# A change to a kernel

A Trainium2 kernel in raw Bass. Each change is traced through the code before it is run; then its result is given, and at the end why.

## The inputs

From the reference program:

~~~python
D_MODEL = 1024
BATCH = 1
SEQ = 1024
DEPTH = 1
DEC_BATCH = 8
DEC_SEQ = 4
PAST_LEN = 2048
PAGE_SIZE = 128
DH = 64
NSA_H = 8
NSA_KVH = 2
NSA_R = NSA_H // NSA_KVH
CMP_L = 32
CMP_S = 16
CMP_HID = 128
SEL_L = 64
SEL_N = 16
WIN = 512
SSD_H = 8
SSD_P = 64
SSD_INNER = SSD_H * SSD_P
SSD_G = 2
SSD_N = 64
SSD_CONV = 4
SSD_CONV_DIM = SSD_INNER + 2 * SSD_G * SSD_N
SSD_CHUNK = 128
DIL_PAIRS = ((128, 1), (512, 4), (2048, 16))
DIL_HG = 4
DIL_H = DIL_HG * len(DIL_PAIRS)
MEM_LEN = 256
MEM_H = 4
MEM_DH = 64
D_FF = 2816
FFN_CONV = 3
Q_BLOCK = 128
EPS = 1e-6
NEG = -1.0e30
FORCE_BONUS = 1.0e4
IN_SIZES = (NSA_H * DH, 6 * NSA_KVH * DH, 3 * NSA_H, SSD_INNER, SSD_CONV_DIM, SSD_H, 3 * DIL_H * DH, 3 * D_MODEL)
IN_COLS = sum(IN_SIZES)
kernel_name = 'hybrid_nsa_ssd_dilated_decoder_step'
~~~

The reference program's inputs, by name, type and shape:

~~~text
x_prompt: float32 [1, 1024, 1024]
x_sample: float32 [8, 4, 1024]
cache_nsa_kv: float32 [1, 160, 128, 4, 2, 64]
cache_nsa_win: float32 [1, 8, 512, 2, 2, 64]
state_ssm: float32 [1, 8, 8, 64, 64]
state_ssd_conv: float32 [1, 8, 3, 768]
cache_dil_w128: float32 [1, 8, 128, 2, 4, 64]
cache_dil_w512: float32 [1, 8, 512, 2, 4, 64]
cache_dil_w2048: float32 [1, 8, 2048, 2, 4, 64]
cache_mem_kv: float32 [1, 8, 256, 2, 4, 64]
state_ffn_conv: float32 [1, 8, 2, 5632]
page_table: int32 [8, 16]
mem_prompt: float32 [1, 256, 1024]
norm_g: float32 [1, 6, 1024]
w_in: float32 [1, 1024, 7968]
nsa_pe: float32 [1, 2, 32, 64]
nsa_cmp_w1: float32 [1, 2, 2048, 128]
nsa_cmp_w2: float32 [1, 2, 128, 64]
ssd_conv_w: float32 [1, 4, 768]
ssd_conv_b: float32 [1, 768]
ssd_dt_bias: float32 [1, 8]
ssd_a_log: float32 [1, 8]
ssd_d: float32 [1, 8]
ssd_norm_g: float32 [1, 512]
w_br_a: float32 [1, 512, 1024]
w_br_b: float32 [1, 512, 1024]
w_br_c: float32 [1, 256, 1024]
w_out: float32 [1, 1024, 1024]
mem_norm_g: float32 [1, 1024]
w_mq: float32 [1, 1024, 256]
w_mkv: float32 [1, 1024, 512]
w_mo: float32 [1, 256, 1024]
ffn_w_up: float32 [1, 1024, 5632]
ffn_conv_w: float32 [1, 3, 5632]
ffn_conv_b: float32 [1, 5632]
ffn_w_down: float32 [1, 2816, 1024]
~~~

## The kernel

This version passes the check below. Parts that the changes do not touch are left out, as marked.

~~~python
from contextlib import ExitStack
import numpy as np
import concourse.bass as bass
from concourse import mybir
F32 = mybir.dt.float32
I32 = mybir.dt.int32
ALU = mybir.AluOpType
ACT = mybir.ActivationFunctionType
AX = mybir.AxisListType
P = 128
D = 1024
DK = D // P
SEQ = 1024
PT = SEQ // P
# ... lines 15 to 22 left out
NSA_H, KVH, NSA_R = 8, 2, 4
# ... lines 24 to 27 left out
SIN = SH * SP
# ... lines 29 to 35 left out
FFK = DFF // P
EPS = 1e-6
# ... lines 38 to 50 left out
COLS = C_MG + 3 * D
O_A, O_B, O_C = 0, NSA_H * DH, NSA_H * DH + SIN
O_COLS = O_C + DG * DH
OK = O_COLS // P
DCOL = 2 * DH + 4
LATE = (512, 2048)
class Stage:
    used = []
    def __init__(self, nc, name):
        self.nc, self.name, self.stack, self.sems = nc, name, ExitStack(), []
    def __enter__(self):
        return self
    def __exit__(self, *exc):
        self.stack.close()
        Stage.used += self.sems
    def sb(self, name, shape, dt=F32):
        return self.stack.enter_context(self.nc.sbuf_tensor(f"{self.name}_{name}", shape, dt))
    def ps(self, name, shape):
        return self.stack.enter_context(self.nc.psum_tensor(f"{self.name}_{name}", shape, F32))
# ... lines 70 to 75 stand in the diff
        nc.release_semaphore(sem)
    Stage.used = []
def stand(eng, aside):
    eng.sem_inc(aside, 1)
def wide(ap, n):
    return ap.unsqueeze(2).broadcast_to([ap.shape[0], ap.shape[1], n])
class Lane:
    def __init__(self, steps, pe=None, act=None, dve=None, pool=None, sp=None):
        self.steps = steps
        self.pe, self.act, self.dve, self.pool, self.sp = pe, act, dve, pool, sp
def together(nc, *plan):
    order = sorted((start + (k + 0.5) * length / lane.steps, i)
                   for i, (lane, start, length) in enumerate(plan) for k in range(lane.steps))
    def turns(eng, programs, early=False):
        own = [program(eng) if program else iter(()) for program in programs]
        if early:
            for program in own:
                next(program, None)
        for _, i in order:
# ... lines 95 to 115 left out
class Dense:
    RING = 4
    def __init__(self, nc, st, u_T, ins, proj, graw, parts):
# ... lines 119 to 123 left out
        self.w_in = [st.sem("w0_in"), st.sem("w1_in")]
        self.product = st.sem("product")
        self.copied = [st.sem("copied_even"), st.sem("copied_odd")]
        self.stored = [st.sem(f"stored{i}") for i in range(self.RING)]
        self.w_k = ins["w_in"][0].rearrange("(k p) n -> p k n", p=P)
        self.w_gate = ins["w_in"][0, :, C_MG:COLS].rearrange("(k p) (b n) -> p k b n", p=P, b=3)
# ... lines 130 to 160 left out
    def load(self, sp, i):
        kind, a, n = self.parts[i]
        if kind == "proj":
            sp.dma_start(self.view(i), self.w_k[:, :, a:a + n]).then_inc(self.w_in[i % 2], 16)
        else:
            for x in range(2):
                m, b = divmod(a + x, 3)
                sp.dma_start(self.view(i)[:, :, x, :], self.w_gate[:, :, b, m * P:(m + 1) * P]).then_inc(self.w_in[i % 2], 16)
# ... lines 169 to 191 left out
    def lane(self, n_units, on_act=(0,), ready=None, settle=True, follows=False, followed=False, one_bank=False, turn=1):
# ... lines 193 to 197 left out
        def pe_program(pe):
            for u in range(lo, hi):
# ... lines 200 to 202 left out
                if j == 0:
                    pe.wait_ge(self.w_in[i % 2], self.landed[i])
# ... lines 205 to 226 left out
                mm.then_inc(self.product, 1)
                yield
        def copy_out(eng, copy, sides):
            for u in range(lo, hi):
                for _ in range(DK // turn - 1):
                    yield
                if u % 2 in sides:
                    rows, cols = self.shape(u)
                    eng.wait_ge(self.product, u + 1)
# ... lines 236 to 247 left out
        def sp_program(sp):
# ... lines 249 to 254 left out
            for u in range(lo, hi):
                for i in range(2, len(parts)):
                    if u in self.loaded_from[i]:
                        sp.wait_ge(self.product, self.over[i - 2])
# ... lines 259 to 269 left out
def front_lanes(nc, st, ins, outs, u_T, x_rows, ident, ident_in, copied):
    RING = 4
# ... lines 272 to 274 left out
    xt = st.sb("x", [P, RING, D])
    junk = st.sb("junk", [P, D])
    ss = st.sb("ss", [P, 4, 2])
# ... lines 278 to 281 left out
    rows = junk[:, :].rearrange("p (t c) -> p t c", c=cols)
    ps = st.ps("ps", [P, 4, P])
    gain_in, gain_turned, gain_ready = st.sem("gain_in"), st.sem("gain_turned"), st.sem("gain_ready")
    x_in, w_in = [st.sem(f"x_in{i}") for i in range(RING)], st.sem("w_in")
    squared, meaned, rooted, scaled = st.sem("squared"), st.sem("meaned"), st.sem("rooted"), st.sem("scaled")
    turned, product, kv_copied, stored = st.sem("turned"), st.sem("product"), st.sem("kv_copied"), st.sem("stored")
    tiles += [(t * P, P, ins["mem_prompt"][0, t * P:(t + 1) * P, :], m_T, 1) for t in range(MEM // P)]
    first, second = range(n), range(n, own)
    def pe_tiles(pe, ts):
        for t in ts:
            m = tiles[t][1]
            for j in range(2):
                pe.wait_ge(scaled, 2 * t + 2)
# ... lines 295 to 300 left out
    def pe_norm(pe):
        pe.wait_ge(ident_in, 16)
        pe.wait_ge(gain_in, 32)
# ... lines 304 to 308 left out
    def pe_memory(pe):
        yield from pe_tiles(pe, second)
        pe.wait_ge(w_in, 16)
        pe.wait_ge(copied, 2 * own)
        for t in range(MEM // P):
# ... lines 314 to 320 left out
            mm.then_inc(product, 1)
            yield
    def root(act, t):
        m, s = tiles[t][1], t % 2
        act.wait_ge(x_in[t % RING], 16 * (t // RING + 1))
        if t >= 1:
            act.wait_ge(squared, t)
        if t >= 2:
            act.wait_ge(scaled, 2 * (t - 1))
        act.activation(junk[0:m, :], xt[0:m, t % RING, :], ACT.Square, accum_out=ss[0:m, 0, s:s + 1]).then_inc(squared, 1)
        act.wait_ge(meaned, t + 1)
        act.activation(ss[0:m, 2, s:s + 1], ss[0:m, 1, s:s + 1], ACT.Sqrt).then_inc(rooted, 1)
    def load(eng, t):
        eng.dma_start(xt[0:tiles[t][1], t % RING, :], tiles[t][2]).then_inc(x_in[t % RING], 16)
    def act_tiles(act, ts):
        for t in ts:
# ... lines 337 to 339 left out
            if t + 1 < own:
                root(act, t + 1)
            yield
            yield
    def act_norm(act):
        root(act, 0)
        yield from act_tiles(act, first)
    def act_memory(act):
        act.dma_start(w[:, :, :], ins["w_mkv"][0].rearrange("(k p) n -> p k n", p=P)).then_inc(w_in, 16)
        yield from act_tiles(act, second)
    def scale(dve, t):
        m, s = tiles[t][1], t % 2
        dve.wait_ge(squared, t + 1)
        dve.tensor_scalar(ss[0:m, 1, s:s + 1], ss[0:m, 0, s:s + 1], 1.0 / D, EPS, ALU.mult, ALU.add).then_inc(meaned, 1)
        dve.wait_ge(rooted, t + 1)
        dve.reciprocal(ss[0:m, 3, s:s + 1], ss[0:m, 2, s:s + 1]).then_inc(scaled, 1)
        dve.wait_ge(scaled, 2 * t + 1)
        dve.tensor_scalar(xt[0:m, t % RING, :], xt[0:m, t % RING, :], ss[0:m, 3, s:s + 1], None, ALU.mult).then_inc(scaled, 1)
# ... lines 358 to 373 left out
    def dve_memory(dve):
        yield from dve_tiles(dve, second)
        for t in range(MEM // P):
            for k in range(DK - 1):
                yield
            dve.wait_ge(product, t + 1)
            dve.tensor_copy(rows[:, t, :], ps[:, :, :].rearrange("p a b -> p (a b)")[:, 0:cols]).then_inc(kv_copied, 1)
            yield
    def sp_norm(sp):
        load(sp, 0)
        sp.dma_start(ident[:, :], ins["k_ident"]).then_inc(ident_in, 16)
        sp.dma_start(grow[:, 0, :], ins["norm_g"][0, 0].rearrange("(k p) -> k p", p=P)).then_inc(gain_in, 16)
        sp.dma_start(grow[:, 1, :], ins["mem_norm_g"][0].rearrange("(k p) -> k p", p=P)).then_inc(gain_in, 16)
# ... lines 387 to 399 left out
def cache_moves(ins, proj, outs):
# ... lines 401 to 425 left out
    kept = []
    kept.append((outs["dil2048_prompt"][0, 0, 0:PAST - SEQ].rearrange("(p a) s h d -> p (a s h d)", p=P), ins["k_pad"]))
    for name, w in (("nsa_win", WIN), ("dil128", 128)):
# ... lines 429 to 432 left out
        for b in range(DB):
            kept.append((o[b, 0:(w - DT) * row].rearrange("(a c) -> a c", a=w - DT),
                         s[b, DT * row:w * row].rearrange("(a c) -> a c", a=w - DT)))
    return moves, kept
# ... lines 437 to 457 left out
def nsa_prompt_lane(nc, st, ins, proj, kc_T, vc, oa_T, ident, dense, raw, raw_in, raw_count):
    assert SEQ // SEL_L <= SEL_N and KVH == 2
    TC, TX = SEQ, SEQ + P
    WT = TX + NCMP_P
# ... lines 462 to 471 left out
    scaled = st.sb("scaled", [P, 2, KVH, WT])
# ... lines 473 to 485 left out
    topped, shifted, exped, inverted, weighted = (st.sem(x) for x in ("topped", "shifted", "exped", "inverted", "weighted"))
    turned, pv, out_made = st.sem("turned"), st.sem("pv"), st.sem("out_made")
    copied = [st.sem("copied_act"), st.sem("copied_dve")]
    tables, stored = st.sem("tables"), st.sem("stored")
# ... lines 490 to 541 left out
    def pe_program(pe):
# ... lines 543 to 567 left out
        def values(s, j):
            group, last = group0[s] + j, n_groups(s) - 1
            pe.wait_ge(copied[group % 2], group // 2 + 1)
            if j == 0 and s >= 1:
                pe.wait_ge(out_made, s)
            pairs = blocks(steps[s][1])[j]
            for at, (c, m, b, t) in enumerate(pairs):
                for g in range(KVH):
                    d = slice(g * DH, (g + 1) * DH)
                    mm = pe.matmul(O[d, :], vcs[0:m, d] if b is None else v[:, b, t, d],
                                   probs_T[0:m, group % 4, 2 * at + g, :],
                                   start=(j == 0 and at == 0), stop=(j == last and at == len(pairs) - 1))
            mm.then_inc(pv, 1)
# ... lines 581 to 591 left out
        for s in range(n):
            for x in range(2):
# ... lines 594 to 600 left out
                for j in half_of(n_groups(s), x):
                    values(s, j)
# ... lines 603 to 623 left out
    def act_program(act):
        def exp(s, br, heads=range(KVH)):
            i = steps[s][1]
            act.wait_ge(shifted, s + 1)
            for g in heads:
                x = probs[:, s % 3, g, first_col[br]:first_col[br] + width_of(i, br)]
                act.activation(x, x, ACT.Exp, scale=DH ** -0.5, bias=neg[:, s % 3, g, br:br + 1],
                               accum_out=sums[:, s % 3, g, br:br + 1]).then_inc(exped, 1)
# ... lines 632 to 766 left out
def dil_prompt_lane(nc, st, ins, proj, o_dil, od_T, ident):
    ROUNDS = [(g, pair) for g in (1, 2, 0) for pair in range(2)]
    NR = len(ROUNDS)
    TW = 3 * P
# ... lines 771 to 776 left out
    scaled = st.sb("scaled", [P, 4, TW])
# ... lines 778 to 789 left out
    tables, stored = st.sem("tables"), st.sem("stored")
    def folded(ap, d):
# ... lines 792 to 834 left out
    def pe_program(pe):
# ... lines 836 to 863 left out
        def values(s):
            n, t = divmod(s, PT)
            group, keys = turn_group[s], key_tiles(s)
            if t == 0:
                pe.wait_ge(v_in[n % 2], v_total[n])
            pe.wait_ge(copied[group % 2], group // 2 + 1)
            if s >= 2:
                pe.wait_ge(out_made, s - s % 2)
            for e, tile in enumerate(keys):
                for h in range(2):
                    d = slice(h * DH, (h + 1) * DH)
                    mm = pe.matmul(O[d, s % 2, :], v[:, n % 2, tile, d], probs_T[:, s % 4, 2 * e + h, :],
                                   start=(e == 0), stop=(e == len(keys) - 1))
            mm.then_inc(pv, 1)
# ... lines 878 to 908 left out
        group, (which, a) = prep_group[n, x], preps[x]
# ... lines 910 to 918 left out
    def act_program(act):
        def exp(s):
            n, t = divmod(s, PT)
            act.wait_ge(shifted, s // 2 + 1)
            for h in range(2):
                x = probs[:, s % 4, h, 0:len(key_tiles(s)) * P]
                act.activation(x, x, ACT.Exp, scale=DH ** -0.5, bias=stat[:, n % 2, t, h:h + 1],
                               accum_out=stat[:, n % 2, t, 2 + h:3 + h]).then_inc(exped, 1)
# ... lines 927 to 1089 left out
    stored = [st.sem("stored_k"), st.sem("stored_v")]
# ... lines 1091 to 1277 left out
def ssd(nc, ins, outs, proj, y_b, ident, beside):
# ... lines 1279 to 1282 left out
    with Stage(nc, "ssd") as st:
# ... lines 1284 to 1315 left out
        junk = st.sb("junk", [P, SIN])
        ss = st.sb("ss", [P, 4])
# ... lines 1318 to 1471 left out
        squared, meaned, rooted, normed = st.sem("squared"), st.sem("meaned"), st.sem("rooted"), st.sem("normed")
        stored = [st.sem("stored0"), st.sem("stored1")]
# ... lines 1474 to 1706 left out
        decayed, inverted = st.sem("decayed"), st.sem("inverted")
# ... lines 1708 to 1788 left out
def nsa_sample_lane(nc, st, ins, proj, kc_T, vc, o_cmp, o_sel, o_win, ident):
# ... lines 1790 to 1819 left out
    I = st.ps("I", [P, P])
# ... lines 1821 to 1829 left out
    stored = st.sem("stored")
# ... lines 1831 to 1979 left out
    def act_program(act):
        def exp(b, br):
            lo, hi = branch[br]
            act.wait_ge(shifted, b * 3 + br + 1)
            act.activation(sc[:, lo:hi], sc[:, lo:hi], ACT.Exp, bias=stat[:, 1, br:br + 1], scale=DH ** -0.5,
                           accum_out=stat[:, 2, br:br + 1]).then_inc(exped, 1)
# ... lines 1986 to 2020 left out
    def dve_program(dve):
# ... lines 2022 to 2025 left out
        for b in range(NB):
# ... lines 2027 to 2054 left out
            dve.reciprocal(stat[:, 3, 3:4], stat[:, 2, 0:1]).then_inc(p_cmp, 1)
# ... lines 2056 to 2089 left out
            link(dve.reciprocal(stat[:, 3, 1:3], stat[:, 2, 1:3]))
# ... lines 2091 to 2137 left out
def dil_sample_lanes(nc, st, ins, proj, o_dil, od_s, ident):
# ... lines 2139 to 2170 left out
    p_copied, rows_made, stored, used = (st.sem(x) for x in ("p_copied", "rows_made", "stored", "used"))
    SMALL = 3 + DB * DT
    B, PAIRS, STORES = 6, DB // 2, 4 + 2
    STEPS = B + PAIRS + 2
# ... lines 2175 to 2226 left out
    def keys_dve(dve):
        yield
        for x in range(NG * DB):
# ... lines 2230 to 2233 left out
            dve.tensor_reduce(s_T[:, g % 2, b * ROWS:(b + 1) * ROWS],
                              prod[:, x % 2].rearrange("p t (h d) -> p (t h) d", d=DH), AX.X, ALU.add).then_inc(reduced, 1)
            yield
    def values_sp(sp):
        load_small(sp, 0)
        yield
        for g in range(NG):
            for s in range(STEPS):
# ... lines 2242 to 2248 left out
                for y in range(g * DB + 2 * (s - B - 1) + VR, g * DB + 2 * (s - B) + VR):
                    if B < s <= B + PAIRS and y < NG * DB:
# ... lines 2251 to 2268 left out
    def pe_program(pe):
        for g in range(NG):
            n = segs(g)
            for s in range(STEPS):
# ... lines 2273 to 2281 left out
                elif B <= s < B + PAIRS:
# ... lines 2283 to 2299 left out
    def act_program(act):
        for g in range(NG):
            for s in range(STEPS):
                if s == 2:
                    act.wait_ge(shifted, g + 1)
                    act.activation(sc[:, :], sc[:, :], ACT.Exp, bias=stat[:, g % 2, 1:2], scale=DH ** -0.5,
                                   accum_out=stat[:, g % 2, 2:3]).then_inc(exped, 1)
                yield
    def dve_program(dve):
# ... lines 2309 to 2313 left out
        for g in range(NG):
            x = g % 2
            for s in range(STEPS):
                if s == 0:
# ... lines 2318 to 2321 left out
                    link(dve.tensor_reduce(sc[:, P:P + DT], own_p[:, :, :], AX.X, ALU.add))
                    link(dve.tensor_tensor(sc[:, P:P + DT], sc[:, P:P + DT], tab[:, x, P:P + DT], ALU.add))
                elif s == 1:
# ... lines 2325 to 2330 left out
                    link(dve.tensor_reduce(stat[:, x, 0:1], sc[:, :], AX.X, ALU.max))
                    dve.tensor_scalar(stat[:, x, 1:2], stat[:, x, 0:1], -(DH ** -0.5), None, ALU.mult).then_inc(shifted, 1)
                elif s == 3:
                    dve.wait_ge(exped, g + 1)
                    link(dve.reciprocal(stat[:, x, 3:4], stat[:, x, 2:3]))
# ... lines 2336 to 2350 left out
                elif s == B + PAIRS:
# ... lines 2352 to 2354 left out
                    dve.tensor_reduce(out[:, x], by_head[:, :, :, :].rearrange("r c h d -> r c d h"), AX.X, ALU.add).then_inc(rows_made, 1)
                yield
    return Lane(NG * DB + 1, None, None, keys_dve, keys_pool, keys_sp), Lane(NG * STEPS, pe_program, act_program, dve_program, values_pool, values_sp)
def branch_weights_lane(nc, st, proj, o_dil, lse, gates):
# ... lines 2359 to 2361 left out
    small_in, cleared, small, gated = st.sem("w_in"), st.sem("w_cleared"), st.sem("w_small"), st.sem("w_gated")
# ... lines 2363 to 2388 left out
    def dve_program(dve):
# ... lines 2390 to 2394 left out
        dve.tensor_reduce(top[:, :, :], over_g, AX.X, ALU.max).then_inc(small, 1)
# ... lines 2396 to 2399 left out
        dve.tensor_reduce(top[:, :, :], over_g, AX.X, ALU.add).then_inc(small, 1)
        dve.wait_ge(small, 6)
        dve.reciprocal(top[:, :, :], top[:, :, :]).then_inc(small, 1)
        dve.wait_ge(small, 7)
        dve.tensor_tensor(over_g, over_g, top[:, :, :].unsqueeze(3).broadcast_to([P, n, DG, NG]), ALU.mult).then_inc(small, 1)
        dve.reciprocal(sums, sums).then_inc(small, 1)
# ... lines 2406 to 2410 left out
def merge_branches(nc, ins, proj, graw, o_cmp, o_sel, o_win, oa_T, od_s, od_T, y_b, ident, lse, gates, o_T, mix_T, taps, w_out, w_out_in, early):
# ... lines 2412 to 2421 left out
    with Stage(nc, "mix") as st:
# ... lines 2423 to 2431 left out
        B = [st.ps(f"B{i}", [P, 512]) for i in range(BANKS)]
# ... lines 2433 to 2437 left out
        spread, weighed, totalled = st.sem("spread"), st.sem("weighed"), st.sem("totalled")
        turned, copied = st.sem("turned"), st.sem("copied")
        a_T_in, a_rows_in = st.sem("a_T_in"), st.sem("a_rows_in")
        w_in = [st.sem("w_in0"), st.sem("w_in1")]
# ... lines 2442 to 2447 left out
        def load_block(sp, m):
            s = m % 2
            for b, (lo, hi) in enumerate(ranges):
                if b == 0:
                    for g in range(KVH):
                        sp.dma_start(wb[g * DH:(g + 1) * DH, s, lo:hi, :], w_a[g, :, :, m * P:(m + 1) * P]).then_inc(w_in[s], 16)
                else:
                    sp.dma_start(wb[:, s, lo:hi, :], branches[b][:, :, m * P:(m + 1) * P]).then_inc(w_in[s], 16)
# ... lines 2456 to 2462 left out
        with nc.Block() as block:
            @block.sync
            def _(sp):
# ... lines 2466 to 2482 left out
                sp.wait_ge(totalled, 2 * len(HALVES))
# ... lines 2484 to 2493 left out
            def _(pe):
# ... lines 2495 to 2525 left out
                pe.wait_ge(totalled, 2 * len(HALVES))
                for m in range(DK):
                    s = m % 2
                    pe.wait_ge(w_in[s], 64 * (m // 2 + 1))
# ... lines 2530 to 2595 left out
            def _(pool):
                clear(nc, pool)
                def total(i):
                    pair, x = HALVES[i]
                    pool.wait_ge(weighed, NG * i + 2)
                    pool.tensor_tensor(parts_T[i][:, 0, :], parts_T[i][:, 0, :], parts_T[i][:, 1, :], ALU.add).then_inc(totalled, 1)
                    pool.wait_ge(weighed, NG * i + 3)
                    pool.wait_ge(totalled, 2 * i + 1)
                    pool.tensor_tensor(o_T[:, 8 + pair, x * half:(x + 1) * half], parts_T[i][:, 0, :], parts_T[i][:, 2, :],
                                       ALU.add).then_inc(totalled, 1)
# ... lines 2606 to 2617 left out
def project_down(nc, lhs_T, weight, gain_row, x_rows, out_rows, ident, rows_out):
    KH, HALF, C, PAIRS = FFK // 2, D // 2, D // 4, PT // 2
    SAMPLES = PT
    EARLY = 5
    ORDER = ([("P1", p) for p in range(PAIRS)] + [("P2", 0), ("P2", 1), ("P2", 2), ("samples", 0), ("P2", 3)]
             + [(m, p) for m in ("P5", "P3", "P6", "P4", "P7") for p in range(PAIRS)])
    OUTS_IN_ORDER = [SAMPLES] + list(range(PT))
    n = len(OUTS_IN_ORDER)
    def after(m, p=PAIRS - 1):
        return ORDER.index((m, p)) + 1
    with Stage(nc, "down") as st:
        gain = st.sb("gain", [P, D])
        gain_c = st.sb("gain_c", [P, C])
        top = st.sb("top", [P, PAIRS, 2, HALF])
        y_s = st.sb("y_s", [P, C])
        w = st.sb("w", [P, FFK, D])
        x_s = st.sb("x_s", [P, C])
        fold = st.sb("fold", [P, 4, NS])
        ss = st.sb("ss", [P, 4, n])
        X = [st.ps(f"X{p}", [P, HALF]) for p in range(PAIRS)]
        Y = [st.ps(f"Y{p}", [P, HALF]) for p in range(PAIRS)]
        gain_in, xs_in, xt_in, xb_in = st.sem("gain_in"), st.sem("xs_in"), st.sem("xt_in"), st.sem("xb_in")
        cuts = dict(B11=[0, 1, 3, 6, KH], B21=[KH, KH + 5, FFK], B12=[0, KH], B22=[KH, FFK])
        w_in = {(b, i): st.sem(f"{b}_in{i}") for b, ends in cuts.items() for i in range(len(ends) - 1)}
        product, folded, totalled = st.sem("product"), st.sem("folded"), st.sem("totalled")
        S_made, T_made = st.sem("S_made"), st.sem("T_made")
        held1, held5, held53, held4 = st.sem("held_P1"), st.sem("held_P5"), st.sem("held_P5_P3"), st.sem("held_P4")
# ... lines 2645 to 2650 stand in the diff
            i, j = int(name[1]) - 1, int(name[2]) - 1
            return w[:, KH * i + k0:KH * i + k1, HALF * j:HALF * (j + 1)]
        def A(name, k0=0, k1=KH, c0=0, c1=SEQ // 2):
            i, j = int(name[1]) - 1, int(name[2]) - 1
            return lhs_T[:, KH * j + k0:KH * j + k1, SEQ // 2 * i + c0:SEQ // 2 * i + c1]
        def later_bank(p):
            return Y[(first_y + p) % PAIRS]
        def quarters(ap):
            return ap.rearrange("p (a c) -> p a c", c=P)
        def kept(part, p):
            return A("A21", 4 * part, 4 * part + 4, P * p, P * (p + 1))
        def bottom(p):
            return w[:, 2 * p:2 * p + 2, HALF:D]
        junk = A("A21", KH - 2, KH)
        def x_of(t):
            p = t % PAIRS
            return A("A12", 2 * p, 2 * p + 2) if t < PAIRS else B("B22", 2 * p, 2 * p + 2)
        def y_of(t):
            return top[:, t] if t < PAIRS else bottom(t - PAIRS)
        def halves(rows):
            return rows.rearrange("t (a c) -> t a c", a=2)
        def chunks(rows):
            return rows.rearrange("t (c j) -> c t j", j=C)
        with nc.Block() as block:
            @block.sync
            def _(sp):
                for b, ends in cuts.items():
                    j = int(b[2]) - 1
                    for i in range(len(ends) - 1):
                        k = slice(ends[i], ends[i + 1])
                        sp.dma_start(w[:, k, HALF * j:HALF * (j + 1)], w_k[:, k, HALF * j:HALF * (j + 1)]).then_inc(w_in[b, i], 16)
                sp.dma_start(x_s[:, :], chunks(x_rows(SAMPLES))).then_inc(xs_in, 16)
                sp.wait_ge(rows_out, 32)
                for c in range(4):
                    sp.dma_start(gain_c[c * NS:(c + 1) * NS, :], gain_row[c * C:(c + 1) * C].partition_broadcast(NS)).then_inc(gain_in, 16)
                sp.dma_start(gain[:, :], gain_row.partition_broadcast(P)).then_inc(gain_in, 16)
                sp.wait_ge(added, 1)
                sp.dma_start(chunks(out_rows(SAMPLES)), y_s[:, :]).then_inc(stored, 16)
                sp.wait_ge(product, after("P3"))
                for t in range(PAIRS):
                    sp.dma_start(x_of(t), halves(x_rows(t))).then_inc(xt_in, 16)
# ... lines 2692 to 2701 stand in the diff
                    for k in range(KH):
                        mm = pe.matmul(bank[:, :], lhs[:, k, P * p:P * (p + 1)], rhs[:, k, :], start=(start and k == 0), stop=(k == KH - 1), skip_group_check=not start)
                    mm.then_inc(product, 1)
                for i in range(len(cuts["B11"]) - 1):
                    pe.wait_ge(w_in["B11", i], 16)
                    for k in range(cuts["B11"][i], cuts["B11"][i + 1]):
                        for p in range(PAIRS):
                            mm = pe.matmul(X[p][:, :], A("A11")[:, k, P * p:P * (p + 1)], B("B11")[:, k, :], start=(k == 0), stop=(k == KH - 1))
                            if k == KH - 1:
                                mm.then_inc(product, 1)
                for i in range(len(cuts["B21"]) - 1):
                    pe.wait_ge(w_in["B21", i], 16)
                for p in range(3):
                    half_product(Y[p], A("A12"), B("B21"), p, True)
                pe.wait_ge(w_in["B12", 0], 16)
                pe.wait_ge(w_in["B22", 0], 16)
                for k in range(FFK):
                    for c in range(4):
                        mm = pe.matmul(sample_bank[c * NS:(c + 1) * NS, 0:C], lhs_T[:, k, SEQ:TOK], w[:, k, c * C:(c + 1) * C],
                                       start=(k == 0), stop=(k == FFK - 1))
                mm.then_inc(product, 1)
                pe.wait_ge(c11, 1)
                half_product(Y[0], A("A12"), B("B21"), 3, True)
                pe.wait_ge(folded, 4)
                pe.wait_ge(squared, 1)
                pe.matmul(sample_bank[:, C:C + 1], fold[:, :, :].rearrange("p c t -> p (c t)"), ss[:, 0, 0:1], start=True, stop=True).then_inc(totalled, 1)
                pe.wait_ge(S_made, 2)
                pe.wait_ge(T_made, 2)
                for p in range(PAIRS):
                    if later_bank(p) is sample_bank:
                        pe.wait_ge(scaled, 1)
                    else:
                        pe.wait_ge(c11, p + 2 if p < 2 else PAIRS)
                    half_product(later_bank(p), A("A21"), B("B12"), p, True)
                pe.wait_ge(S_made, 6)
                for p in range(PAIRS):
                    pe.wait_ge(held5, p + 1)
                    half_product(later_bank(p), A("A12"), B("B22"), p, False)
                pe.wait_ge(T_made, 4)
                for p in range(PAIRS):
                    pe.wait_ge(held1, p + 1)
                    half_product(X[p], A("A11"), B("B12"), p, False)
                pe.wait_ge(T_made, 8)
                for p in range(PAIRS):
                    pe.wait_ge(held53, p + 1)
                    half_product(later_bank(p), A("A22"), B("B21"), p, True)
                pe.wait_ge(S_made, 8)
                for p in range(PAIRS):
                    pe.wait_ge(c12, p + 1)
                    half_product(X[p], A("A11"), B("B11"), p, False)
            @block.scalar
            def _(act):
                def root(i):
                    act.wait_ge(meaned, i + 1)
                    act.activation(ss[:, 2, i:i + 1], ss[:, 1, i:i + 1], ACT.Sqrt).then_inc(rooted, 1)
                def square(i, made, count):
                    act.wait_ge(made, count)
                    act.activation(junk, y_of(i - 1), ACT.Square, accum_out=ss[:, 0, i:i + 1]).then_inc(squared, 1)
                    root(i)
                act.wait_ge(rows_out, 32)
                for p in range(PAIRS):
                    act.wait_ge(product, after("P1", p))
                    act.copy(top[:, p, 0, :], X[p][:, :]).then_inc(held1, 1)
                act.wait_ge(product, after("samples", 0))
                act.activation(y_s[:, :], sample_bank[:, 0:C], ACT.Square, accum_out=ss[:, 0, 0:1]).then_inc(squared, 1)
                root(0)
                act.wait_ge(S_made, 4)
                for p in range(PAIRS):
                    act.wait_ge(product, after("P5", p))
                    act.copy(kept(0, p), quarters(later_bank(p)[:, :])).then_inc(held5, 1)
                for p in range(PAIRS):
                    act.wait_ge(product, after("P3", p))
                    act.copy(kept(1, p), quarters(later_bank(p)[:, :])).then_inc(held53, 1)
                for p in range(PAIRS):
                    if p >= 1:
                        act.wait_ge(squared, 1 + p)
                    square(1 + p, c12, p + 1)
# ... lines 2779 to 2787 stand in the diff
                    for k0, k1 in ((0, EARLY), (EARLY, KH)):
                        dve.tensor_tensor(out[:, k0:k1, :], a[:, k0:k1, :], b[:, k0:k1, :], op).then_inc(made, 1)
                def corner(p):
                    dve.wait_ge(held1, p + 1)
                    dve.wait_ge(product, after("P2", p))
                    y = Y[0] if p == 3 else Y[p]
                    dve.tensor_tensor(top[:, p, 0, :], top[:, p, 0, :], y[:, :], ALU.add).then_inc(c11, 1)
                def scale(i, total, out, src, gains):
                    dve.tensor_scalar(ss[:, 1, i:i + 1], total, 1.0 / D, EPS, ALU.mult, ALU.add).then_inc(meaned, 1)
                    dve.wait_ge(rooted, i + 1)
                    dve.reciprocal(ss[:, 3, i:i + 1], ss[:, 2, i:i + 1]).then_inc(inverted, 1)
                    dve.wait_ge(inverted, i + 1)
                    dve.scalar_tensor_tensor(out, src, ss[:, 3, i:i + 1], gains, ALU.mult, ALU.mult).then_inc(scaled, 1)
                def finish(t):
                    dve.wait_ge(squared, t + 2)
                    scale(t + 1, ss[:, 0, t + 1:t + 2], y_of(t), y_of(t), gain[:, :].rearrange("p (a c) -> p a c", a=2))
                dve.tensor_tensor(fold[:, 0, :], ident[:, 0:NS], ident[:, NS:2 * NS], ALU.add).then_inc(folded, 1)
                for c in (2, 3):
                    dve.wait_ge(folded, c - 1)
                    dve.tensor_tensor(fold[:, 0, :], fold[:, 0, :], ident[:, c * NS:(c + 1) * NS], ALU.add).then_inc(folded, 1)
                dve.wait_ge(folded, 3)
                dve.tensor_copy(fold[:, 1:4, :], fold[:, 0, :].unsqueeze(1).broadcast_to([P, 3, NS])).then_inc(folded, 1)
                two(A("A21"), A("A21"), A("A22"), ALU.add, S_made)
                dve.wait_ge(S_made, 2)
                dve.wait_ge(product, after("P1"))
                two(A("A11"), A("A21"), A("A11"), ALU.subtract, S_made)
                for p in range(3):
                    corner(p)
                dve.wait_ge(product, after("samples", 0))
                two(B("B12"), B("B12"), B("B11"), ALU.subtract, T_made)
                corner(3)
                dve.wait_ge(totalled, 1)
                dve.wait_ge(gain_in, 80)
                scale(0, sample_bank[:, C:C + 1], y_s[:, :], sample_bank[:, 0:C], gain_c[:, :])
                dve.wait_ge(S_made, 4)
                two(A("A12"), A("A12"), A("A11"), ALU.subtract, S_made)
                dve.wait_ge(T_made, 2)
                dve.wait_ge(product, after("P5"))
                two(B("B12"), B("B22"), B("B12"), ALU.subtract, T_made)
                dve.wait_ge(T_made, 4)
                two(B("B11"), B("B12"), B("B11"), ALU.subtract, T_made)
                two(B("B21"), B("B21"), B("B12"), ALU.subtract, T_made)
                for p in range(PAIRS):
                    dve.wait_ge(held53, p + 1)
                    dve.wait_ge(product, after("P6", p))
                    dve.tensor_tensor(quarters(top[:, p, 1, :]), kept(1, p), quarters(X[p][:, :]), ALU.add).then_inc(c12, 1)
                    if p == PAIRS - 1:
# ... lines 2835 to 2857 stand in the diff
def past_rows(g_T):
    return g_T[:, FFK - 1, TOK - PAST_GROUPS * P:TOK].rearrange("p (g c) -> p g c", c=P)
def load_past(eng, ins, g_T, sem):
    src = ins["state_ffn_conv"][0].rearrange("b r (n c) -> (b r) n c", c=P)
    for b in range(PAST_BLOCKS):
        groups = len(range(b, 2 * FFK, PAST_BLOCKS))
        eng.dma_start(past_rows(g_T)[b * PAST_ROWS:(b + 1) * PAST_ROWS, 0:groups], src[:, b::PAST_BLOCKS, :]).then_inc(sem, 16)
def load_up(eng, ins, w, w_in, m, slot):
    w_up = ins["ffn_w_up"][0].rearrange("(k p) (a n) -> p k a n", p=P, a=2)
    for a in range(2):
        eng.dma_start(w[:, slot, :, a, :], w_up[:, :, a, bass.ds(m * P, P)]).then_inc(w_in[slot], 16)
def ffn_up(nc, ins, outs, u_T, g_T, w, w_in, taps, past, ident, moved, rows_out):
    quarter, half = TOK // 4, TOK // 2
    KH = DK // 2
    K = 3
    pad = K - 1
    seg = DT + pad
    s0 = pad + SEQ
    width = s0 + DB * seg
    conv = width - pad
# ... lines 2878 to 2880 left out
    ORDER = [(p, x) for p in ("P1", "P2", "P6", "P7", "P5", "P3", "P4") for x in range(2)]
# ... lines 2882 to 2885 left out
    RING = 7
    TURNS = NB // 2 - 1
    def after(p, x):
        return NP + ORDER.index((p, x)) + 1
    with Stage(nc, "ffn") as st:
# ... lines 2891 to 2894 left out
        kept = st.sb("kept", [P, 2, 2, quarter])
# ... lines 2896 to 2900 left out
        product, st_copied = st.sem("product"), st.sem("state_copied")
        T_made, S_made = st.sem("T_made"), st.sem("S_made")
# ... lines 2903 to 2913 left out
        def added(it, slot, name):
# ... lines 2915 to 2927 left out
        def n_of(it, slot, per, add=0):
            return it * (2 * per) + (per * slot + add)
        with nc.Block() as block:
            @block.sync
            def _(sp):
                with sp.Fori(0, NB // 2 - 1) as it:
                    for slot in range(2):
                        sp.wait_ge(product, n_of(it, slot, NP, 2 * NP))
                        load_up(sp, ins, w, w_in, it * 2 + 2 + slot, slot)
# ... lines 2937 to 2940 left out
            def _(pe):
                last_reader = dict(P2="C11", P6="U", P5="V", P7="W", P3="C12", P4="C21")
                operands = dict(P1=(lambda slot: A(slot, 0, 0), lambda x: B(0, 0, x)), P2=(lambda slot: A(slot, 0, 1), lambda x: B(1, 0, x)),
                                P6=(lambda slot: S[:, 0], lambda x: t_of(1, x)), P7=(lambda slot: S[:, 1], lambda x: B(0, 1, x)),
# ... lines 2945 to 2947 left out
                inputs_made = dict(P6=(2, 4), P7=(5, 6), P4=(7, 8))
                def block_products(it, slot):
                    pe.wait_ge(w_in[slot], it * 32 + 32)
                    for i, (p, x) in enumerate(ORDER):
# ... lines 2952 to 2954 left out
                        else:
                            name = f"{last_reader[q]} {'s' if q == 'P3' and y == 1 else y}"
                            pe.wait_ge(summed, added(it, slot, name) - (NA if i < RING else 0))
                        if p in weights_made:
                            pe.wait_ge(S_made, n_of(it, slot, 4, weights_made[p]))
                        if p in inputs_made:
                            pe.wait_ge(T_made, inputs_made[p][x])
# ... lines 2962 to 2965 left out
                        mm.then_inc(product, 1)
                pe.sem_inc(product, NP)
# ... lines 2968 to 2981 left out
            def _(act):
                def hold(it, slot):
                    act.wait_ge(summed, added(it, slot, "C12 s") - NA)
                    for x in range(2):
                        act.wait_ge(product, n_of(it, slot, NP, after("P1", x)))
                        act.copy(kept[:, 0, x, :], bank("P1", x)[:, 0:quarter]).then_inc(held, 1)
# ... lines 2988 to 3008 left out
            def _(dve):
# ... lines 3010 to 3015 left out
                def made(it, slot, p, x):
                    dve.wait_ge(product, n_of(it, slot, NP, after(p, x)))
                def first_sums(it, slot):
                    dve.wait_ge(packed, n_of(it, slot, 2, 2))
                    for x in range(2):
# ... lines 3021 to 3023 left out
                        add(h[:, slot, 0, at:at + quarter], kept[:, 0, x, :], bank("P2", x)[:, 0:quarter])
                    for x in range(2):
                        made(it, slot, "P6", x)
                        add(kept[:, 1, x, :], kept[:, 0, x, :], bank("P6", x)[:, 0:quarter])
                def second_half(it, slot, a, p):
                    row = h[:, slot, a, :]
                    for x in range(2):
                        made(it, slot, p, x)
                        at, n = pad + half + quarter * x, quarter if x == 0 else cut
                        add(row[:, at:at + n], kept[:, 0, x, 0:n], bank(p, x)[:, 0:n])
                    add(segments(row)[:, :, pad:seg], kept[:, 0, 1, cut:quarter].rearrange("p (b t) -> p b t", t=DT),
                        bank(p, 1)[:, cut:quarter].rearrange("p (b t) -> p b t", t=DT))
                def second_sums(it, slot):
                    for x in range(2):
                        made(it, slot, "P5", x)
                        dve.wait_ge(summed, added(it, slot, f"U {x}"))
                        add(kept[:, 0, x, :], kept[:, 1, x, :], bank("P5", x)[:, 0:quarter])
                    dve.wait_ge(summed, added(it, slot, "V 1"))
                    second_half(it, slot, 1, "P7")
                    for x in range(2):
                        add(kept[:, 1, x, :], kept[:, 1, x, :], bank("P7", x)[:, 0:quarter])
                    second_half(it, slot, 0, "P3")
                    for x in range(2):
                        made(it, slot, "P4", x)
                        dve.wait_ge(summed, added(it, slot, f"W {x}"))
                        at = pad + quarter * x
                        add(h[:, slot, 1, at:at + quarter], kept[:, 1, x, :], bank("P4", x)[:, 0:quarter])
                def convolve(it, slot, a):
                    row, out = h[:, slot, a, :], c[:, a, 0:conv]
                    base = 12 + 3 * a
                    if a == 0:
# ... lines 3055 to 3058 left out
                        dve.wait_ge(summed, added(it, slot, "C21 1"))
# ... lines 3060 to 3082 left out
                for x in range(2):
                    dve.tensor_tensor(t_of(0, x), B(0, 1, x), B(0, 0, x), ALU.subtract).then_inc(T_made, 1)
                    dve.wait_ge(T_made, 2 * x + 1)
                    dve.tensor_tensor(t_of(1, x), B(1, 1, x), t_of(0, x), ALU.subtract).then_inc(T_made, 1)
                for x in range(2):
                    dve.tensor_tensor(B(0, 1, x), B(1, 1, x), B(0, 1, x), ALU.subtract).then_inc(T_made, 1)
                dve.wait_ge(T_made, 4)
                for x in range(2):
                    dve.tensor_tensor(t_of(2, x), B(1, 0, x), t_of(1, x), ALU.subtract).then_inc(T_made, 1)
# ... lines 3092 to 3103 left out
            def _(pool):
                clear(nc, pool)
                def weights(it, slot):
                    pool.wait_ge(w_in[slot], it * 32 + 32)
                    pool.wait_ge(product, n_of(it, slot, NP, after("P3", 1) - NP))
                    n = n_of(it, slot, 4)
                    pool.tensor_tensor(S[:, 1], A(slot, 0, 0), A(slot, 1, 0), ALU.subtract).then_inc(S_made, 1)
                    pool.tensor_tensor(A(slot, 1, 0), A(slot, 1, 0), A(slot, 1, 1), ALU.add).then_inc(S_made, 1)
                    pool.wait_ge(S_made, n + 2)
                    pool.tensor_tensor(S[:, 0], A(slot, 1, 0), A(slot, 0, 0), ALU.subtract).then_inc(S_made, 1)
                    pool.wait_ge(S_made, n + 3)
                    pool.tensor_tensor(S[:, 2], A(slot, 0, 1), S[:, 0], ALU.subtract).then_inc(S_made, 1)
                def pack(it, slot):
                    pool.wait_ge(summed, added(it, slot, "C21 1"))
# ... lines 3118 to 3145 left out
def tail(nc, ins, g_T, u_T, up_w, up_in, past, past_in, w_out_in, keys_in, x_first, mem_kv, x_rows, x2, gain_cols, gain_rows, ident):
    HD, MT, RING, C = DG * DH, MEM // P, 5, D // 4
    SCALE = DH ** -0.5
    mix_T, w_out, SLOT = g_T[:, 0:DK, :], g_T[:, DK:2 * DK, 0:D], 2 * DK
    with Stage(nc, "tail") as st:
        w_mq = st.sb("w_mq", [P, DK, HD])
        w_mo = st.sb("w_mo", [P, 2, D])
        gain = st.sb("gain", [P, 2, D])
# ... lines 3154 to 3157 left out
        y_a = st.sb("y_a", [P, D])
        y_d = st.sb("y_d", [P, D])
        x_n = st.sb("x_n", [P, D])
# ... lines 3161 to 3176 left out
        ps_a = st.ps("ps_a", [P, D])
# ... lines 3178 to 3183 left out
        y_x, u_x, px = y_d[:, 0:C], y_d[:, C:2 * C], y_d[:, 2 * C:D].rearrange("p (n k) -> p n k", k=MEM)
        xn_x, xs_x, px_T = x_n[:, 0:C], x_n[:, C:2 * C], x_n[:, 2 * C:D].rearrange("p (a k) -> p a k", k=P)
        x_x = g_T[:, SLOT + RING, 0:C]
        gain_in, g_in, gain_c_in = st.sem("gain_in"), st.sem("g_in"), st.sem("gain_c_in")
        mq_in, mo_in, kv_in, vs_in = st.sem("mq_in"), st.sem("mo_in"), st.sem("kv_in"), st.sem("vs_in")
        x_in = [x_first[0]] + [st.sem(f"x_in{i}") for i in range(1, RING)] + [x_first[1]]
        stored = [st.sem(f"stored{i}") for i in range(RING + 1)]
# ... lines 3191 to 3209 left out
        def slot(t):
            return g_T[:, SLOT + t % RING, 0:D]
        def load_x(sp, t):
            sp.dma_start(slot(t), x_rows(t)).then_inc(x_in[t % RING], 16)
        def mean(dve, ss, i, squared, meaned):
            dve.wait_ge(squared, i + 1)
            dve.tensor_scalar(ss[:, 1, i:i + 1], ss[:, 0, i:i + 1], 1.0 / D, EPS, ALU.mult, ALU.add).then_inc(meaned, 1)
        def root(act, ss, i, meaned, rooted):
            act.wait_ge(meaned, i + 1)
            act.activation(ss[:, 2, i:i + 1], ss[:, 1, i:i + 1], ACT.Sqrt).then_inc(rooted, 1)
        def inverse(dve, ss, i, rooted, inverted):
            dve.wait_ge(rooted, i + 1)
            dve.reciprocal(ss[:, 3, i:i + 1], ss[:, 2, i:i + 1]).then_inc(inverted, 1)
            dve.wait_ge(inverted, i + 1)
        def first_sp(sp):
# ... lines 3225 to 3232 left out
            sp.dma_start(gain[:, 0, :], gain_rows[0].partition_broadcast(P)).then_inc(gain_in, 16)
            sp.dma_start(w_mo[:, :, :], ins["w_mo"][0].rearrange("(k p) n -> p k n", p=P)).then_inc(mo_in, 16)
            sp.dma_start(gain[:, 1, :], gain_rows[1].partition_broadcast(P)).then_inc(gain_in, 16)
# ... lines 3236 to 3382 left out
        def x_act(act):
            def square(i, out, src):
                act.activation(out, src, ACT.Square, accum_out=ss_x[:, 0, i:i + 1]).then_inc(squared_x, 1)
            def branch_norm(i):
                root(act, ss_x, i, meaned_x, rooted_x)
# ... lines 3388 to 3394 left out
            root(act, ss_x, 1, meaned_x, rooted_x)
# ... lines 3396 to 3400 left out
            for n in range(2):
                mm = act.activation(px[:, n, :], S[0][:, n * MEM:(n + 1) * MEM], ACT.Exp, bias=stat_s[:, 1, n:n + 1], scale=SCALE,
                                    accum_out=stat_s[:, 2, n:n + 1])
# ... lines 3404 to 3423 left out
        def x_dve(dve):
            def inverse_root(i):
                dve.wait_ge(folded_x, i + 1)
                dve.tensor_scalar(ss_x[:, 1, i:i + 1], S[1][:, C:C + 1], 1.0 / D, EPS, ALU.mult, ALU.add).then_inc(meaned_x, 1)
# ... lines 3428 to 3463 left out
            dve.tensor_reduce(stat_s[:, 0, :], S[0][:, :].rearrange("p (n k) -> p n k", k=MEM), AX.X, ALU.max).then_inc(topped_x, 1)
# ... lines 3465 to 3468 left out
            dve.reciprocal(stat_s[:, 3, :], stat_s[:, 2, :]).then_inc(inverse_x, 1)
# ... lines 3470 to 3545 left out
        def b_act(act):
            for t in range(PT):
# ... lines 3548 to 3551 left out
                act.activation(u2[:, :, :].rearrange("p k n -> p (k n)"), slot(t), ACT.Square,
                               accum_out=ss_b[:, 0, t:t + 1]).then_inc(squared_b, 1)
# ... lines 3554 to 3782 left out
def decoder_step(nc, ins, outs):
# ... lines 3784 to 3803 left out
    def gain(i):
# ... lines 3805 to 3813 left out
    moves, kept = cache_moves(ins, proj, outs)
# ... lines 3815 to 3818 left out
    with Stage(nc, "mixer") as part:
# ... lines 3820 to 3824 left out
        with Stage(nc, "d") as d_st:
# ... lines 3826 to 3836 left out
            with Stage(nc, "dilp") as own, Stage(nc, "dils") as own_s:
                prompt = dil_prompt_lane(nc, own, ins, proj, o_dil, od_T, ident)
                scores, values = dil_sample_lanes(nc, own_s, ins, proj, o_dil, od_s, ident)
# ... lines 3840 to 3884 left out
def constants():
# ... lines 3886 to 3902 left out
    root = DH ** 0.5
# ... lines 3904 to 3949 left out
def kernel(**inputs):
# ... lines 3951 to 3958 left out
    for name, shape in OUTS:
        outs[name] = nc.dram_tensor(f"out_{name}", shape, F32, kind="ExternalOutput").ap()
# ... lines 3961 to 3963 left out
~~~

## The check

Each version is built for the chip and then run in the instruction-level simulator with its race detector on. The run must end, and the outputs must be finite and agree with the reference within bounds. A version can fail by a data race, a semaphore race, a deadlock, NaN or inf, wrong values, a read of memory that it has not written, or a refusal by the build. The simulator fills memory that was never written with NaN and refuses most reads of bytes that still belong to an earlier tile.

## Change 1, to the kernel above

~~~diff
--- before.py
+++ after.py
@@ -70,6 +70,10 @@
     def sem(self, name):
         self.sems.append(self.nc.alloc_semaphore(f"{self.name}_{name}"))
         return self.sems[-1]
+def clear_of(nc, pool, sems):
+    for sem in sems:
+        pool.sem_clear(sem)
+        nc.release_semaphore(sem)
 def clear(nc, pool):
     for sem in Stage.used:
         pool.sem_clear(sem)
@@ -2645,6 +2649,8 @@
         c11, c12, c2 = st.sem("c11"), st.sem("c12"), st.sem("c21_c22")
         squared, meaned, rooted, inverted = st.sem("squared"), st.sem("meaned"), st.sem("rooted"), st.sem("inverted")
         scaled, added, stored = st.sem("scaled"), st.sem("added"), st.sem("stored")
+        halved, added_b = st.sem("halved"), st.sem("added_b")
+        last_ss = st.sb("last_ss", [P, 2])
         w_k = weight.rearrange("(k p) n -> p k n", p=P)
         sample_bank, first_y = Y[3], 1
         def B(name, k0=0, k1=KH):
@@ -2692,10 +2698,12 @@
                 sp.wait_ge(T_made, 4)
                 for t in range(PAIRS, PT):
                     sp.dma_start(x_of(t), halves(x_rows(t))).then_inc(xb_in, 16)
-                for t in range(PT):
+                for t in range(PT - 1):
                     sp.wait_ge(added, t + 2)
                     sp.dma_start(halves(out_rows(t)), y_of(t)).then_inc(stored, 16)
-                sp.wait_ge(stored, 16 * n)
+                sp.wait_ge(added, PT + 1)
+                sp.dma_start(halves(out_rows(PT - 1))[:, 0, :], y_of(PT - 1)[:, 0, :]).then_inc(stored, 16)
+                sp.wait_ge(stored, 16 * (n + 1))
             @block.tensor
             def _(pe):
                 def half_product(bank, lhs, rhs, p, start):
@@ -2779,9 +2787,16 @@
                 for p in range(PAIRS):
                     act.wait_ge(product, after("P4", p))
                     act.copy(bottom(p)[:, 0, :], later_bank(p)[:, :]).then_inc(held4, 1)
-                for p in range(PAIRS):
+                for p in range(PAIRS - 1):
                     act.wait_ge(squared, 1 + PAIRS + p)
                     square(1 + PAIRS + p, c2, 2 * p + 2)
+                act.wait_ge(squared, 2 * PAIRS)
+                for x in range(2):
+                    act.wait_ge(halved, x + 1)
+                    act.activation(junk[:, x, 0:HALF], y_of(PT - 1)[:, x, :], ACT.Square, accum_out=last_ss[:, x:x + 1]).then_inc(squared, 1)
+                root(PT)
+                act.wait_ge(added_b, 1)
+                act.dma_start(halves(out_rows(PT - 1))[:, 1, :], y_of(PT - 1)[:, 1, :]).then_inc(stored, 16)
             @block.vector
             def _(dve):
                 def two(out, a, b, op, made):
@@ -2835,23 +2850,49 @@
                         dve.wait_ge(S_made, 6)
                         two(A("A11"), A("A22"), A("A11"), ALU.subtract, S_made)
                     finish(p)
-                for p in range(PAIRS):
+                def last_tile():
+                    p, t = PAIRS - 1, PT - 1
+                    dve.wait_ge(held4, p + 1)
+                    dve.wait_ge(product, after("P7", p))
+                    dve.tensor_tensor(bottom(p)[:, 0, :], bottom(p)[:, 0, :], X[p][:, :], ALU.add).then_inc(halved, 1)
+                    dve.tensor_tensor(quarters(bottom(p)[:, 1, :]), kept(0, p), quarters(X[p][:, :]), ALU.add).then_inc(halved, 1)
+                    dve.wait_ge(squared, PT + 2)
+                    dve.tensor_tensor(last_ss[:, 0:1], last_ss[:, 0:1], last_ss[:, 1:2], ALU.add).then_inc(folded, 1)
+                    dve.wait_ge(folded, 5)
+                    dve.tensor_scalar(ss[:, 1, PT:n], last_ss[:, 0:1], 1.0 / D, EPS, ALU.mult, ALU.add).then_inc(meaned, 1)
+                    dve.wait_ge(rooted, n)
+                    dve.reciprocal(ss[:, 3, PT:n], ss[:, 2, PT:n]).then_inc(inverted, 1)
+                    dve.wait_ge(inverted, n)
+                    for a in range(2):
+                        dve.scalar_tensor_tensor(y_of(t)[:, a, :], y_of(t)[:, a, :], ss[:, 3, PT:n], gain[:, HALF * a:HALF * (a + 1)],
+                                                 ALU.mult, ALU.mult).then_inc(scaled, 1)
+                    dve.wait_ge(scaled, n + 1)
+                    dve.wait_ge(xb_in, 16 * PAIRS)
+                    dve.tensor_tensor(y_of(t)[:, 1, :], y_of(t)[:, 1, :], x_of(t)[:, 1, :], ALU.add).then_inc(added_b, 1)
+                for p in range(PAIRS - 1):
                     dve.wait_ge(held4, p + 1)
                     dve.wait_ge(product, after("P7", p))
                     dve.tensor_tensor(bottom(p)[:, 0, :], bottom(p)[:, 0, :], X[p][:, :], ALU.add).then_inc(c2, 1)
                     dve.tensor_tensor(quarters(bottom(p)[:, 1, :]), kept(0, p), quarters(X[p][:, :]), ALU.add).then_inc(c2, 1)
                     finish(PAIRS + p)
+                last_tile()
             @block.gpsimd
             def _(pool):
                 clear(nc, pool)
                 pool.wait_ge(scaled, 1)
                 pool.wait_ge(xs_in, 16)
                 pool.tensor_tensor(y_s[:, :], y_s[:, :], x_s[:, :], ALU.add).then_inc(added, 1)
-                for t in range(PT):
+                for t in range(PT - 1):
                     pool.wait_ge(scaled, t + 2)
                     if t % PAIRS == 0:
                         pool.wait_ge(xt_in if t < PAIRS else xb_in, 16 * PAIRS)
                     pool.tensor_tensor(y_of(t), y_of(t), x_of(t), ALU.add).then_inc(added, 1)
+                passed = [*w_in.values(), xs_in, xt_in, gain_in, totalled, S_made, T_made, held1, held5, held53, c11]
+                clear_of(nc, pool, passed)
+                for sem in passed:
+                    st.sems.remove(sem)
+                pool.wait_ge(scaled, n)
+                pool.tensor_tensor(y_of(PT - 1)[:, 0, :], y_of(PT - 1)[:, 0, :], x_of(PT - 1)[:, 0, :], ALU.add).then_inc(added, 1)
 PAST_ROWS = DB * 2
 PAST_BLOCKS = P // PAST_ROWS
 PAST_GROUPS = -(-2 * FFK // PAST_BLOCKS)
~~~

### Trace

1. The diff, hunk by hunk.
   - Hunk 1 adds `clear_of(nc, pool, sems)`, which clears and releases a given list.
   - Hunk 2 adds semaphores `halved` and `added_b`, and SBUF `last_ss` [P, 2].
   - Hunk 3 (SP) stores tiles 0 to 6 whole, then half 0 of tile 7, and waits on `stored` at 16*(n+1).
   - Hunk 4 (ACT) squares tiles 4 to 6 as before. Tile 7 is squared in two halves into `last_ss`, then rooted, and ACT stores half 1.
   - Hunk 5 (DVE) adds `last_tile()`. It touches `bottom(3)`, bank X[3], `halved`, `folded`, `meaned`, `inverted`, `scaled` and `added_b`.
   - Hunk 5 (Pool) adds tiles 0 to 6, clears 14 names mid-program, removes them from `st.sems`, then adds half 0 of tile 7.

2. Constants: PT = 8, PAIRS = 4, n = 9, HALF = 512, KH = 11. The count of `squared` is 1 for the samples, 5 after the top tiles and 8 after `square(5..7)`. ACT waits `2 * PAIRS` = 8, then increments to 9 and 10. DVE waits `PT + 2` = 10. This closes exactly.

3. `meaned`: `scale(0)` and `finish(0..6)` give 8, and `last_tile` makes 9. `root(PT)` waits `i + 1` = 9 and writes `ss[:, 2, 8:9]`. `rooted` then reaches 9, which is `dve.wait_ge(rooted, n)`. `inverted` goes from 8 to 9, matching the wait on n. The column `PT:n` is 8:9, inside the width of 9.

4. `folded`: the first add gives 1, c = 2 and 3 give 3, and the copy gives 4. The new add gives 5, and `dve.wait_ge(folded, 5)` can be met only by it. PE's wait for 4 came before `totalled`, which DVE awaited long before, so the fifth increment cannot disturb it.

5. `scaled`: 8 after `finish(6)`, then 9 (a = 0) and 10 (a = 1). Pool waits 9 and touches only half 0; DVE waits 10 before touching half 1. Both increments come from the one in-order VectorE queue, and the Trainium skill's PSUM page calls that queue strict FIFO. So 9 is the first half's increment.

6. `added`: 1 for the samples, 2 to 8 for t = 0 to 6, and 9 for the last half. SP's loop waits 2 to 8, then `PT + 1` = 9. `stored`: 1 sample DMA, 7 whole tiles, 1 SP half and 1 ACT half make 10 DMAs, or 160. The wait is 16*10 = 160. Two queues share this semaphore, but the only wait needs the full total, so no partial count can satisfy it.

7. Data in `last_tile`. Does ACT read a half before it is written? `halved` 1 follows the write of `bottom(3)[:, 0, :]` and `halved` 2 the write of `[:, 1, :]`. ACT waits `x + 1` for each. Does DVE overwrite a half that ACT still reads? The scaling follows `squared` at 10, after both ACT reads. DVE's own read-after-write of both halves is ordered by the same chain: halved, ACT, squared, DVE. A VectorE read-after-write needs such a wait by the skill's VectorE page, and one is there.

8. `last_ss` is written by ACT through `accum_out` in columns 0 and 1 before `squared` reaches 10. DVE adds them in place, waits `folded` 5 and then reads column 0. `ss[:, 1]` goes to ACT through `meaned`, and `ss[:, 3]` is read after `inverted` 9. Nothing is read unwritten.

9. `junk` is `A("A21", 9, 11)`, shape [P, 2, 512]. `junk[:, x, 0:HALF]` matches the [P, 512] source. The wait on `squared` 8 orders it after the previous full write, and x = 0 and x = 1 are disjoint. `kept` reaches k = 7 at most, so k = 9 and 10 are clear of the DVE read of `kept(0, 3)`.

10. The final adds. Pool reads `x_of(7)[:, 0, :]` after its own wait `xb_in` 64 at t = 4. DVE reads half 1 after its own `dve.wait_ge(xb_in, 16 * PAIRS)`. Pool writes `y[:, 0]` and DVE writes `y[:, 1]`, so they are disjoint. SP stores half 0 after `added` 9 and ACT stores half 1 after `added_b` 1, into different DRAM columns.

11. PSUM: DVE reads X[3] twice after `product` reaches P7 of p = 3, PE's last write there. ACT's copies are from Y banks. No other engine is on X[3].

12. The mid-program clear is the serious place. Pool arrives after `scaled` 8, hence after DVE's whole program through `finish(6)`, and that passed `product` P7 of p = 2. Each name, with its last waiters:
   - `w_in` (8 semaphores): each reaches 16 and each is waited by PE before the samples product. Closed through `product`.
   - `xs_in`, `xt_in`: 16 and 64, waited only by Pool, at full totals.
   - `gain_in`: 4 + 1 DMAs make 80, and DVE waits 80 before `scale(0)`.
   - `totalled`: one increment, waited by DVE.
   - `S_made`: total 8. PE waits 8 before P7 of p = 0. ACT's wait for 4 precedes `held5`, `held53` and `held4`, and DVE waits on `held4`.
   - `T_made`: total 8. PE waits 8 before P4.
   - `held1`, `held5`, `held53`: total 4 each. PE waits 4 before P6, P3 and P4 of p = 3, and DVE's waits on `held1` and `held53` lie before `finish(6)`.
   - `c11`: total 4. `later_bank(3)` is Y[0], so PE waits PAIRS = 4 there, before P5's last product.

13. Is SP's `sp.wait_ge(T_made, 4)` ordered before the clear, since SP otherwise trails on stores? The `xb_in` DMAs are issued after that wait, and Pool waited `xb_in` 64 at t = 4. Closed. SP's later waits are on `added` and `stored`, neither cleared.

14. Does anything still to run wait on a cleared name? `last_tile` uses held4, product, squared, folded, rooted, inverted, scaled and xb_in. ACT uses squared, halved, meaned and added_b. PE's remaining product waits on c12. None is in `passed`; `xb_in`, which DVE still needs, was left out of it.

15. The released names are removed from `st.sems`, so no second release follows. The pool block is built last in this stage, so no later line of it allocates one. `halved` and `added_b` stay in `st.sems` for the usual clear. How many semaphores are live at allocation lies in omitted lines.

16. Space. NS = 32 and TOK = 1056. The stage holds 4096 + 1024 + 16384 + 1024 + 90112 + 1024 + 512 + 144 = 114320 bytes. With `g_T` at 22*1056*4 = 92928 and `ident` at 512, that is 207760. `last_ss` adds 8, making 207768 against about 212,800. Other persistent tensors are in omitted lines, but growth is 8 bytes before any padding.

17. Operands: `ss[:, 3, 8:9]` and `last_ss[:, 0:1]` are [P, 1] or plain SBUF. Pool touches SBUF only. All shapes are [P, 512] in pairs, and both SBUF inputs start at partition 0.

18. Weighing: every count matches and every new access is ordered. The riskiest item is clearing `T_made` while SP is an indirect waiter; Pool's `xb_in` wait closes it. The residual doubt is in the unseen semaphore budget, the unseen space total and the shared `stored`. The forecast is that the version passes.

Verdict before the run: it passes the check (chance of passing: 86 in 100).

### Result

The version passed the check. It also gave the right result on a Trainium2 chip.

## Why change 1 passed

A near version failed with a semaphore race:

~~~text
SemaphoreRace: Pool (I-25557) clears semaphore 194:down_c12 from 4 to 0 and is not ordered after PE (I-25274)'s wait for it >= 4, which this update can make false again: on hardware the wait may pass before that, after it, or never.
~~~

From that version to this one:

~~~diff
--- before.py
+++ after.py
@@ -2888,5 +2888,5 @@
                         pool.wait_ge(xt_in if t < PAIRS else xb_in, 16 * PAIRS)
                     pool.tensor_tensor(y_of(t), y_of(t), x_of(t), ALU.add).then_inc(added, 1)
-                passed = [*w_in.values(), xs_in, xt_in, gain_in, totalled, S_made, T_made, held1, held5, held53, c11, c12]
+                passed = [*w_in.values(), xs_in, xt_in, gain_in, totalled, S_made, T_made, held1, held5, held53, c11]
                 clear_of(nc, pool, passed)
                 for sem in passed:
~~~

The weak place is the early `clear_of(nc, pool, passed)`. Pool reaches it after `pool.wait_ge(scaled, t + 2)` with t = 6, so after `scaled` 8. That proves DVE's `finish(6)`, and through it PE's P7 product for p = 2, but nothing about P7 for p = 3. Before that last product PE still has to pass `pe.wait_ge(c12, p + 1)`, with p = 3, hence 4.

The passing list ends at `c11` and leaves `c12` in `st.sems`. The near version added `c12`. Its message names that pair: Pool clears `down_c12` from 4 to 0, not ordered after PE's wait for >= 4. The rule, from the message, is that a clear must be ordered after every wait it could make false again.

The 18 semaphores in `passed` (8 from `w_in` and 10 more) meet it. The last PE waits on them lie before P7 for p = 3: `S_made` 8 stands before the whole P7 loop, `T_made` 8 and `held53` before P4 products. SP's `sp.wait_ge(T_made, 4)` precedes its `xb_in` loads, which Pool awaited at t = 4. `xb_in` itself is rightly kept, since DVE waits on it in `last_tile`.

The trace in hindsight. The forecast was right. Step 12 decided it, with step 14's "PE's remaining product waits on c12", the very wait in the near version's message.

Step 1 is false in "clears 14 names": `passed` holds the 8 semaphores of `w_in` and 10 more, 18 in all. It is harmless, because step 12 goes through every one of them.

Step 11 is false in "ACT's copies are from Y banks": `act.copy(top[:, p, 0, :], X[p][:, :])` reads X, X[3] included. It is harmless, because PE waits `held1` 4 before P6 for p = 3.

Step 17 is false in "All shapes are [P, 512] in pairs": the `quarters(...)` add uses [P, 4, 128] and the `last_ss` add [P, 1].

Step 15's semaphore count and step 16's total, with `g_T` taken as `lhs_T`, rest on left-out lines; the pass settles both doubts, and the shared `stored`, for this build.

To carry over. When a semaphore clear moves into the middle of a stage and each cleared name is waited for at its full total, as here, list every wait on each cleared name on every engine and show that the clearing engine's own waits come after the last of them; a wait guarding a last loop trip that has not been proved done keeps its semaphore out of the list.
